# A change to a kernel

A Trainium2 kernel in raw Bass. Each change is traced through the code before it is run; then its result is given, and at the end why.

## The inputs

From the reference program:

~~~python
D_MODEL = 1024
BATCH = 1
SEQ = 256
DEPTH = 1
MIX_WIDTH = D_MODEL
HYENA_WIDTH = MIX_WIDTH // 2
HYENA_ORDER = 2
HYENA_GROUPS = 8
SHORT_CONV_WIDTH = 3
FILTER_EMB_DIM = 33
FILTER_BANDS = (FILTER_EMB_DIM - 1) // 2
FILTER_HIDDEN = 64
DECAY_TARGET = 1e-2
FAST_DECAY_PCT = 0.3
SLOW_DECAY_PCT = 1.5
ATTN_WIDTH = MIX_WIDTH - HYENA_WIDTH
ATTN_HEADS = 4
ATTN_HEAD_DIM = ATTN_WIDTH // (2 * ATTN_HEADS)
Q_BLOCK = 128
HYENA_COLS = (HYENA_ORDER + 1) * HYENA_WIDTH
IN_COLS = HYENA_COLS + 3 * ATTN_WIDTH
N_EXPERTS = 16
EC_CAPACITY_FACTOR = 2
EXPERT_FF = 2816
NORM_EPS = 1e-6
DEPTH_2 = 2
D_FF = 2816
PLE_DIM = 256
CONV_WIDTH = 3
CONV_CH = 512
S5_CH = 512
S5_GROUP = 16
S5_GROUPS = S5_CH // S5_GROUP
S5_STATE = 64
AB_IN = 3 * CONV_CH + S5_CH
N_HEADS = 8
HEAD_DIM = 128
N_KV_HEADS = 2
IDX_HEADS = 8
IDX_DIM = 64
TOPK_MAX = 256
C_SIZES = (N_HEADS * HEAD_DIM, N_KV_HEADS * HEAD_DIM, N_KV_HEADS * HEAD_DIM,
           IDX_HEADS * IDX_DIM, IDX_DIM, IDX_HEADS)
def setup_inputs(seed=0):
    out = dict(first_inputs(seed))
    for name, value in second_inputs(seed + 1).items():
        if name != "x":
            out[name + "_2"] = value
    return out
def setup_inputs(seed=0):
    import zlib
    import numpy as np
    out = dict(_drawn_inputs(seed))
    spreads = {}
    factors = {'filt_freq': 2.883,
     'hyena_norm_g': 3.883,
     'lambda_k1': 3.225,
     'lambda_k2': 2.883,
     'subln_g': 4.519,
     'ffn_norm_g': 4.702,
     'final_norm_g': 8.278,
     's5_lam_re_2': 64.0,
     's5_lam_im_2': 64.0,
     's5_log_dt_2': 64.0,
     's5_b_re_2': 64.0,
     's5_b_im_2': 64.0,
     's5_c_re_2': 64.0,
     's5_c_im_2': 64.0,
     's5_b_glu_2': 64.0,
     's5_w_glu_2': 2.764}
    for name, (base, spread) in spreads.items():
        noise = np.random.default_rng([zlib.crc32(name.encode()), seed]).standard_normal(out[name].shape)
        drawn = base * np.exp(spread * noise) if base else spread * noise
        out[name] = jnp.asarray(drawn.astype(out[name].dtype))
    for name, factor in factors.items():
        out[name] = (out[name] * factor).astype(out[name].dtype)
    return out
~~~

## The kernel

This version passes the check below. Parts that the changes do not touch are left out, as marked.

~~~python
import math
from contextlib import ExitStack
import numpy as np
import concourse.bass as bass
from concourse import mybir
F32 = mybir.dt.float32
F32R = mybir.dt.float32r
I32 = mybir.dt.int32
ALU = mybir.AluOpType
ACT = mybir.ActivationFunctionType
AX = mybir.AxisListType.X
P = 128
S = 256
ST = S // P
D = 1024
DK = D // P
EPS = 1e-6
HY = 512
HC = HY // P
# ... lines 20 to 23 left out
HEADS, DH = 4, 64
# ... lines 25 to 39 left out
S5G, S5C, S5N = 32, 16, 64
# ... lines 41 to 44 left out
SLOT = 3072
SLOTS = 8
WIDE = 12
FIRST_WIDE = DK + 3
WIDE_USES = 3 * DK * NE
# ... lines 50 to 55 stand in the diff
FIX = {}
_at = 0
for _n, _w in [("ident", P), ("ones", P), ("ones0", P), ("group_mean", P), ("mask_b", 2), ("mask_c", 2), ("seed1", P), ("seed2", P), ("slot_no", CAP),
# ... lines 59 to 66 left out
R0 = HT0 + DK * S
# ... lines 68 to 73 left out
HIGHS = 6
class InOrder:
# ... lines 76 to 78 left out
        self.engine = engine
        return self
    def __call__(self, instruction):
        self.count += 1
        instruction.then_inc(self.done, 1)
        self.engine.wait_ge(self.done, self.count)
class Ring:
    def __init__(self):
        self.marks = [0] * WIDE
        self.last = [-1] * WIDE
        self.mark = {}
        self.freed = {}
    @staticmethod
    def slot_of(n):
        if FIRST_WIDE <= n < FIRST_WIDE + WIDE_USES:
            return (n - FIRST_WIDE + FIRST_WIDE % SLOTS) % WIDE
        if FIRST_NARROW <= n < FIRST_NARROW + NARROW_USES:
            return (n - FIRST_NARROW) % NARROW
        return n % SLOTS
# ... lines 98 to 100 left out
        self.mark[n] = self.marks[s]
        self.freed[n] = self.last[s] + 1
        self.last[s] = n
# ... lines 104 to 110 left out
class Stage:
    def __init__(self, tensor, scalar, vector, gpsimd=None):
        self.tensor, self.scalar, self.vector = tensor, scalar, vector
        self.gpsimd = gpsimd or (lambda pool: None)
# ... lines 115 to 122 left out
def meet(k, name, engine, i):
    engine.drain().then_inc(k.passed[name], 1)
    for other in ENGINES:
        if other != name:
            engine.wait_ge(k.passed[other], i + 1)
def setup(nc, stack):
    k = Core()
    k.nc = nc
    base = -(-nc.sbuf_base // 32) * 32
    place = lambda name, at, shape, dt: nc.alloc_sbuf_tensor_at(name, shape, dt, offset=base + 4 * at)
    at_arena, at_work = SLOTS * SLOT, SLOTS * SLOT + ARENA
    k.ring = place("ring", 0, [P, SLOTS * SLOT], F32)
    k.arena = place("arena", at_arena, [P, ARENA], F32)
    k.work = place("work", at_work, [P, WORK], F32)
# ... lines 137 to 141 left out
    k.w_low = place("w_low", 0, [P, SLOTS * SLOT // D, DK, P], F32R)
    k.w_high = place("w_high", at_work + 6144, [P, HIGHS, DK, P], F32R)
    k.hT_low = place("hT_low", at_arena + HT0, [P, DK, S], F32R)
    k.hT_high = place("hT_high", at_arena + R0 + 7168, [P, DK, S], F32R)
    k.gate_high = [place(f"gate_high{i}", at_work + 4096 * i, [P, DK // 2, D], F32R) for i in range(2)]
# ... lines 147 to 152 stand in the diff
    k.begin = {}
    k.h_splits = k.w_splits = k.w_highs = 0
    made = {}
    def sem(name):
        if name not in made:
            made[name] = stack.enter_context(nc.semaphore(name))
        return made[name]
    k.sem = sem
    k.vector_order, k.pool_order = InOrder(sem("vector_order")), InOrder(sem("pool_order"))
    k.slot_ready = [k.sem(f"slot_ready{i}") for i in range(WIDE)]
    k.ready = lambda n: k.slot_ready[Ring.slot_of(n)]
    k.slot_freed = k.sem("slot_freed")
    k.use = Ring()
    k.passed = {name: k.sem(f"{name}_passed") for name in ENGINES}
    k.x = k.arena[:, X0:X0 + ST * D].rearrange("p (t d) -> p t d", t=ST)
    k.hT = k.arena[:, HT0:HT0 + DK * S].rearrange("p (k s) -> p k s", k=DK)
# ... lines 169 to 171 left out
def fix(k, name):
    a, w = FIX[name]
    return k.arena[:, a:a + w]
def slot(k, n, width=SLOT):
    s = Ring.slot_of(n)
    if s >= SLOTS:
        return k.work[:, (s - SLOTS) * SLOT:(s - SLOTS) * SLOT + width]
    return k.ring[:, s * SLOT:s * SLOT + width]
def area(core, at, width, /, **shape):
    return view(core.arena[:, R0 + at:R0 + at + width], **shape)
def work(core, at, width, /, **shape):
    return view(core.work[:, at:at + width], **shape)
def view(v, /, **shape):
    if not shape:
        return v
    names = list(shape)
    return v.rearrange(f"p ({' '.join(names)} z) -> p {' '.join(names)} z", **shape)
# ... lines 189 to 201 left out
    step(vector.scalar_tensor_tensor(out=out, in0=n, scalar=-c1, in1=angle, op0=ALU.mult, op1=ALU.add))
    step(vector.scalar_tensor_tensor(out=out, in0=n, scalar=-c2, in1=out, op0=ALU.mult, op1=ALU.add))
    step(vector.scalar_tensor_tensor(out=out, in0=n, scalar=-c3, in1=out, op0=ALU.mult, op1=ALU.add))
# ... lines 205 to 220 left out
    b.taps = area(k, 0, 4096, t=ST, n=4)
    b.mag = area(k, 4096, 1024, b=2)
# ... lines 223 to 231 left out
    b.prods = area(k, 7168, 2048, n=4), work(k, 9216, 2048, n=4)
# ... lines 233 to 256 left out
POOL_SPLITS = (2, 4, 6)
DVE_SPLITS = tuple(c for c in range(W_IN_TILES) if c not in POOL_SPLITS)
def prologue(k, t, first_out):
    sem = k.sem
# ... lines 261 to 267 left out
    column_done, convolved, copied, centre_put = sem("column_done"), sem("convolved"), sem("copied"), sem("centre_put")
    win_high, win_split, hT_high, hT_split = (sem(f"ffn_{s}") for s in ("w13_high", "w13_split", "h_high", "h_split"))
# ... lines 270 to 277 left out
    mix_put, skip_put, pool_split = sem("mix_put"), sem("skip_put"), sem("pool_split")
    sq_put, ms_done, at_root, at_inverse = sem("sq_put"), sem("ms_done"), sem("at_root"), sem("at_inverse")
    k.h_splits, k.w_splits, k.w_highs = DK, len(DVE_SPLITS), W_IN_TILES
# ... lines 281 to 288 left out
    v_parts = (k.w_high[:, 20 % HIGHS:], k.w_low[:, 20:])
# ... lines 290 to 297 left out
    def raw(c):
        return slot(k, c // 3)[:, (c % 3) * D:(c % 3 + 1) * D].rearrange("p (k f) -> p k f", k=DK)
# ... lines 300 to 424 left out
        def outputs(h):
            pe.wait_ge(aT_put, h + 1)
            for kc in range(ST):
                last = pe.matmul(k.ps[:, 7, 0:S], b.v[:, kc, h * P:(h + 1) * P], b.aT[:, h % 2, kc, :],
                                 start=(kc == 0), stop=(kc == ST - 1))
            last.then_inc(o_done, 1)
        pe.wait_ge(fixed_loaded, 16)
        pe.wait_ge(normed, 2)
        for bank in range(4):
# ... lines 434 to 526 left out
        def put(c):
            act.wait_ge(column_done, c + 1)
            if c < 12:
                act.activation(b.u[:, c, :], k.ps[:, c % 3, 0:S], ACT.Identity, scale=conv_w[:, 12 + c:13 + c],
                               bias=conv_b[:, c:c + 1]).then_inc(centre_put, 1)
            else:
                act.wait_ge(freq_ready, FREQS)
                act.activation(b.qk[:, c - 12, :], k.ps[:, c % 3, 0:S], ACT.Copy).then_inc(copied, 1)
# ... lines 535 to 584 left out
        for i, kk in enumerate(KK_ORDER):
# ... lines 586 to 640 left out
        step = k.vector_order.on(dve)
        def low(c):
            if c in POOL_SPLITS:
                return
            dve.wait_ge(win_high, c + 1)
            dve.tensor_tensor(k.w_low[:, c], raw(c), k.w_high[:, c % HIGHS].bitcast(F32), ALU.subtract).then_inc(win_split, 1)
# ... lines 647 to 683 left out
        def gate(o, c):
            if c == 0:
                dve.wait_ge(gated, HC * o)
            dve.wait_ge(wave_done, HC * o + c + 1)
            dve.wait_ge(skip_put, HC * o + c + 1)
            step(dve.scalar_tensor_tensor(out=z[:, c, :], in0=wave_bank(c), scalar=b.inv[:, 4 * o + c:4 * o + c + 1],
                                          in1=b.zsk[:, c, :], op0=ALU.mult, op1=ALU.add))
            dve.tensor_tensor(z[:, c, :], z[:, c, :], b.u[:, 4 * o + c, :], ALU.mult).then_inc(gated, 1)
# ... lines 692 to 728 left out
        for i, kk in enumerate(KK_ORDER):
# ... lines 730 to 822 left out
        for kk in chunks:
# ... lines 824 to 845 left out
    sem = k.sem
# ... lines 847 to 852 left out
    router_loaded, h_high, h_split = sem("router_loaded"), sem("ffn_h_high"), sem("ffn_h_split")
    h_before = k.h_splits
    k.h_splits = h_before + ST
# ... lines 856 to 868 left out
    slot_of = area(k, 7136, 32, t=ST)
# ... lines 870 to 936 left out
        def scaled(t):
            act.activation(h[:, t, :], k.x[:, t, :], ACT.Copy, scale=m[:, 4 + t:5 + t]).then_inc(r_ready, 1)
            act.activation(h_parts[0][:, t, :], k.x[:, t, :], ACT.Copy, scale=m[:, 4 + t:5 + t]).then_inc(h_high, 1)
# ... lines 940 to 950 left out
        for kk in range(DK):
# ... lines 952 to 955 left out
        step = k.vector_order.on(dve)
# ... lines 957 to 1006 left out
    def gpsimd(pool):
        for t in range(ST):
            pool.wait_ge(r_ready, 2 + t)
            pool.wait_ge(h_high, h_before + t + 1)
            pool.tensor_tensor(h_parts[1][:, t, :], h[:, t, :], h_parts[0][:, t, :].bitcast(F32), ALU.subtract).then_inc(h_split, 1)
# ... lines 1012 to 1014 left out
    sem = k.sem
# ... lines 1016 to 1024 left out
    per = 3 * DK
    mark = [k.use.landing(base + n) for n in range(per)]
# ... lines 1027 to 1055 left out
    def gpsimd(pool):
        with pool.Fori(1, NE) as e:
            pool.wait_ge(gate_up_done, e + 1)
            pool.tensor_copy(xe, k.xin[:, :, bass.ds(e * CAP, CAP)]).then_inc(x_ready, 1)
# ... lines 1060 to 1117 left out
    def scalar(act):
        act.wait_ge(sem("weight_ready"), 2)
        act.dma_start(k.final_g, final_norm_g.partition_broadcast(P)).then_inc(sem("g_loaded"), 16)
        rates.scalar(act)
        with act.Fori(0, NE) as e:
            act.wait_ge(gate_up_done, e + 2)
            for half in range(2):
                act.activation(silu[:, half * FH:(half + 1) * FH], k.ps[:, half, 0:FH], ACT.Silu).then_inc(silu_put, 1)
            act.wait_ge(turned, e + 1)
            act.activation(hidT[:, 0:4, :], k.ps[:, 4, :], ACT.Copy).then_inc(hidT_put, 1)
# ... lines 1128 to 1151 left out
        step = k.vector_order.on(dve)
        for n, bank in enumerate(EARLY_BANKS):
# ... lines 1154 to 1160 left out
    for _ in range(count):
# ... lines 1162 to 1164 left out
        last = pe.matmul(k.ps[:, bank, :], k.weightT[:, q, t * P:(t + 1) * P], k.Y[:, q, half * 512:(half + 1) * 512],
                         start=(q == parts[0]), stop=(q == parts[-1]))
# ... lines 1167 to 1169 left out
        self.k, self.x_put, self.bank = k, k.sem("x_put"), k.sem("x_turned")
# ... lines 1171 to 1183 left out
    def scalar(self, act):
        self.copy(act, lambda out, src: act.activation(out, src, ACT.Copy), (1, 3))
# ... lines 1186 to 1188 left out
    sem = k.sem
# ... lines 1190 to 1202 left out
    def scalar(act):
        act.wait_ge(sem("down_done"), NE)
        k.begin[0].scalar(act)
        act.wait_ge(ms_ready, 3)
        act.activation(m[:, 2:4], m[:, 2:4], ACT.Sqrt).then_inc(root, 1)
        turn.scalar(act)
    def vector(dve):
        step = k.vector_order.on(dve)
# ... lines 1211 to 1224 left out
    def gpsimd(pool):
        k.begin[0].gpsimd(pool)
    return Stage(tensor, scalar, vector, gpsimd)
class NormAndTurn:
    def __init__(self, k, sums_done, sums_before, factor, bank=4, ahead=0, seed=None, behind=None):
        sem = k.sem
        self.bank, self.ahead = bank, ahead
        self.spare = (7, 0) if bank == 4 else (7, 7)
        self.k, self.sums_done, self.sums_before, self.factor = k, sums_done, sums_before, factor
# ... lines 1234 to 1243 left out
    def of(self, t, a, w=1):
# ... lines 1245 to 1283 left out
        write = lambda out, src, g, b: act.activation(out, src, ACT.Identity, scale=g, bias=b)
        last = self.copy(act, write, [(0, 0), (0, 1)])
# ... lines 1286 to 1290 left out
        step = k.vector_order.on(dve)
# ... lines 1292 to 1313 left out
def residual(k, pe, seed, tiles=range(ST)):
    for t in tiles:
        for kk in range(DK):
# ... lines 1317 to 1325 left out
def ffn(k, u, base, slots=SLOTS, beside=None, project=None):
    sem = k.sem
    (h_high, h_split, w13_high, w2_high, w13_split, w2_split, pair_done, silu_put, hidden_put,
     hidden_high, hidden_split, sums_done) = (
        sem(f"ffn_{s}") for s in ("h_high", "h_split", "w13_high", "w2_high", "w13_split", "w2_split", "pair_done", "silu_put", "hidden_put", "hidden_high", "hidden_split",
                                  "sums_done"))
# ... lines 1332 to 1334 left out
    sums = area(k, 4 * S, 2 * S, n=2)
    rest_put, sum_put = sem("ffn_rest_put"), sem("ffn_sum_put")
    bank = lambda c, w: 4 + 2 * (c % 2) + w
    assert R0 + 3072 <= ARENA - PARTS
    before = FC * u
    h_before, w_before, high_before = k.h_splits, k.w_splits, k.w_highs
    k.h_splits, k.w_splits, k.w_highs = h_before + DK, w_before + 2 * FC, high_before + 2 * FC
# ... lines 1342 to 1345 left out
    def raw(c, w):
        return slot(k, base + c)[:, w * D:(w + 1) * D].rearrange("p (k f) -> p k f", k=DK)
    def tensor(pe):
# ... lines 1349 to 1361 left out
        def down(c, e=0):
# ... lines 1363 to 1365 left out
            def part(t, half, i, j):
# ... lines 1367 to 1398 left out
    def pair_low(engine, c, w, e=0):
        engine.wait_ge(w13_high, e * (2 * UNROLL) + (high_before + 2 * c + w + 1))
        engine.tensor_tensor(k.w13[:, c % 2, w, 1], raw(c, w), k.w13[:, c % 2, w, 0].bitcast(F32),
                             ALU.subtract).then_inc(w13_split, 1)
    def first_highs(act):
        for w in range(2):
            pair_high(act, 0, w)
    def first_lows(pool):
        for w in range(2):
            pair_low(pool, 0, w)
    k.begin[u] = Stage(None, first_highs, None, first_lows)
    def scalar(act):
        def down_high(c, e=0):
            if c:
                act.wait_ge(k.slot_freed, e * UNROLL + (base + c - 1))
            act.activation(k.w2[:, c % 2, 0], slot(k, base + c)[:, 2 * D:3 * D], ACT.Copy).then_inc(w2_high, 1)
        def chunk(c, e=0):
            for w in range(2):
                act.wait_ge(pair_done, e * (2 * UNROLL) + (2 * (before + c) + w + 1))
                act.activation(sums[:, w, :], k.ps[:, bank(c, w), S:2 * S], ACT.Copy).then_inc(rest_put, 1)
# ... lines 1419 to 1423 left out
            act.activation(k.hidsplit[:, c % 2, 0], hidden[:, c % 2, :], ACT.Copy).then_inc(hidden_high, 1)
# ... lines 1425 to 1430 left out
        for kk in range(DK):
            act.activation(k.hsplit[:, 0, kk, :], k.hT[:, kk, :], ACT.Copy).then_inc(h_high, 1)
# ... lines 1433 to 1435 left out
        with act.Fori(0, TURNS) as e:
            for c in range(UNROLL):
# ... lines 1438 to 1443 stand in the diff
            dve.wait_ge(w2_high, e * UNROLL + (before + c + 1))
            dve.tensor_tensor(k.w2[:, c % 2, 1], slot(k, base + c)[:, 2 * D:3 * D], k.w2[:, c % 2, 0].bitcast(F32),
                              ALU.subtract).then_inc(w2_split, 1)
        def chunk(c, e=0):
            for w in range(2):
                dve.wait_ge(rest_put, e * (2 * UNROLL) + (2 * (before + c) + w + 1))
                dve.tensor_tensor(sums[:, w, :], sums[:, w, :], k.ps[:, bank(c, w), 0:S], ALU.add).then_inc(sum_put, 1)
# ... lines 1451 to 1456 left out
            dve.tensor_tensor(k.hidsplit[:, c % 2, 1], hidden[:, c % 2, :], k.hidsplit[:, c % 2, 0].bitcast(F32),
                              ALU.subtract).then_inc(hidden_split, 1)
# ... lines 1459 to 1462 left out
        for kk in range(DK):
            dve.wait_ge(h_high, h_before + kk + 1)
            dve.tensor_tensor(k.hsplit[:, 1, kk, :], k.hT[:, kk, :], k.hsplit[:, 0, kk, :].bitcast(F32),
                              ALU.subtract).then_inc(h_split, 1)
# ... lines 1467 to 1473 left out
            chunk(c)
        norm.vector(dve)
# ... lines 1476 to 1481 stand in the diff
    return Stage(tensor, scalar, vector, gpsimd)
def s5_small(k):
    small = fix(k, "small").rearrange("p (n i) -> p n i", n=16)
    return lambda i: small[:, i, :]
class Rates:
    def __init__(self, k):
        self.k, self.sm = k, s5_small(k)
# ... lines 1489 to 1491 left out
    def scalar(self, act):
        sm = self.sm
        act.wait_ge(self.loaded, 16)
        act.activation(self.dt, self.dt, ACT.Exp).then_inc(self.exp1, 1)
        act.wait_ge(self.exp_arg, 1)
        act.activation(sm(2), sm(2), ACT.Exp).then_inc(self.mag_put, 1)
        act.wait_ge(self.sin_arg, 3)
        act.activation(sm(4), sm(4), ACT.Sin).then_inc(self.sin_done, 1)
        act.activation(sm(5), sm(5), ACT.Sin).then_inc(self.sin_done, 1)
    def vector(self, dve):
        step, sm = self.k.vector_order.on(dve), self.sm
# ... lines 1503 to 1506 left out
        dve.tensor_tensor(sm(2), lr, dt, ALU.mult).then_inc(self.exp_arg, 1)
        step(dve.tensor_tensor(sm(3), li, dt, ALU.mult))
        step(range_reduce(step, dve, sm(4), sm(3), sm(5)))
        step(dve.scalar_tensor_tensor(out=sm(5), in0=sm(4), scalar=-1.0, in1=sm(4), op0=ALU.mult, op1=ALU.max))
        dve.tensor_scalar(sm(5), sm(5), -1.0, math.pi / 2, ALU.mult, ALU.add).then_inc(self.sin_arg, 1)
# ... lines 1512 to 1522 left out
        step(dve.tensor_tensor(sm(9), sm(9), sm(10), ALU.add))
        step(dve.tensor_tensor(sm(9), sm(9), sm(6), ALU.mult))
        step(dve.tensor_tensor(sm(10), sm(8), lr, ALU.mult))
# ... lines 1526 to 1555 stand in the diff
                hh = slice(h, h + rows)
                a1, a2 = (a[:, 0:rows * n].rearrange("p (i t) -> p i t", t=n) for a in (m1, m2))
                step(pool.tensor_tensor(a1, cosT[:, hh, 0:n], pr[:, hh], ALU.mult))
                step(pool.tensor_tensor(a2, sinT[:, hh, 0:n], pi[:, hh], ALU.mult))
                step(pool.tensor_tensor(cosT[:, hh, n:2 * n], a1, a2, ALU.subtract))
                step(pool.tensor_tensor(a1, cosT[:, hh, 0:n], pi[:, hh], ALU.mult))
# ... lines 1562 to 1595 stand in the diff
    names = ("bc_turned", "bc_put", "input_done", "v_parts", "v_put", "w_put", "s_put", "s_put_dve", "y_done",
             "gelu_arg", "z_put", "glu_done", "sig_put", "ya_put", "yb_put")
    q = {s: sem(f"s5_{s}") for s in names}
    B = {"column_done": 22, "copied": 10}
# ... lines 1600 to 1620 stand in the diff
        return k.ps[:, 4 + c, 0:S]
    def turn_blocks(pe):
        pe.wait_ge(q["bc_put"], 1)
        for n in range(4):
            for j in range(4):
# ... lines 1626 to 1685 stand in the diff
        pe.wait_ge(q["ya_put"], 2)
        for kk in range(2):
# ... lines 1688 to 1699 left out
        for kk in range(2, 4):
# ... lines 1701 to 1709 left out
        pe.drain().then_inc(k.slot_freed, 3)
        norm.tensor(pe)
# ... lines 1712 to 1725 stand in the diff
        for c in range(4):
            act.wait_ge(q["glu_done"], c + 1)
            act.activation(u[:, c, :], glu_bank(c), ACT.Sigmoid, bias=fix(k, "b_glu")[:, c:c + 1]).then_inc(q["sig_put"], 1)
        act.wait_ge(q["ya_put"], 4)
        act.wait_ge(q["y_done"], 8)
        k.begin[1].scalar(act)
        norm.scalar(act)
    def vector(dve):
        step = k.vector_order.on(dve)
        def gate(j):
            dve.wait_ge(q["copied"], B["copied"] + 4 + 3 * j + 3)
            h, gc, gb, y = gates[:, j, 0, :], gates[:, j, 1, :], gates[:, j, 2, :], mixT[:, j, :]
            step(dve.tensor_tensor(h, h, gc, ALU.mult))
            step(dve.tensor_scalar(y, h, conv_w[:, 8 + j:9 + j], None, ALU.mult))
            step(dve.scalar_tensor_tensor(out=y[:, 1:S], in0=h[:, 0:S - 1], scalar=conv_w[:, 4 + j:5 + j], in1=y[:, 1:S],
                                          op0=ALU.mult, op1=ALU.add))
            step(dve.scalar_tensor_tensor(out=y[:, 2:S], in0=h[:, 0:S - 2], scalar=conv_w[:, j:j + 1], in1=y[:, 2:S],
                                          op0=ALU.mult, op1=ALU.add))
            dve.tensor_tensor(y, y, gb, ALU.mult).then_inc(q["ya_put"], 1)
# ... lines 1745 to 1781 stand in the diff
            dve.wait_ge(q["sig_put"], c + 1)
            dve.tensor_tensor(mixT[:, 4 + c, :], z[:, c, :], u[:, c, :], ALU.mult).then_inc(q["yb_put"], 1)
# ... lines 1784 to 1802 stand in the diff
    n_proj = base + 3
    p_sb = slot(k, n_proj)[:, 2 * D:2 * D + 2 * S].rearrange("p (k s) -> p k s", k=2)
    proj_done = k.sem("ple_proj_done")
    def project(pe, t):
        if t == 0:
            pe.wait_ge(k.ready(n_proj), k.use.mark[n_proj])
# ... lines 1809 to 1815 left out
def ple(k, u, base, project, out=None):
    sem = k.sem
    proj_done, gate_done, sig_put, part_put, turned, x_put, stored = (
        sem(f"ple_{s}") for s in ("proj_done", "gate_done", "sig_put", "part_put", "turned", "x_put", "stored"))
    before = 2 * ST * u
    h_high, h_split, w_high, w_split = (sem(f"ffn_{s}") for s in ("h_high", "h_split", "w13_high", "w13_split"))
    h_before, w_before, high_before = k.h_splits, k.w_splits, k.w_highs
    k.h_splits, k.w_splits, k.w_highs = h_before + DK, w_before + DK, high_before + DK
    low = k.w_low.rearrange("p c k f -> p c (k f)")
    w_parts = lambda kk: (k.gate_high[kk // 4][:, kk % 4], low[:, 3 * Ring.slot_of(base + kk // 3) + kk % 3])
    raw = lambda kk: slot(k, base + kk // 3)[:, (kk % 3) * D:(kk % 3 + 1) * D]
    sig = area(k, 1024, 2048, n=4)
    def tensor(pe):
        project(pe, 1)
        for kk in range(DK):
            pe.wait_ge(h_split, h_before + kk + 1)
            pe.wait_ge(w_split, w_before + kk + 1)
# ... lines 1833 to 1857 left out
        for kk in range(DK):
# ... lines 1859 to 1875 left out
        for kk in range(DK):
# ... lines 1877 to 1895 left out
    def gpsimd(pool):
        if out is None:
            pool.wait_ge(w_split, w_before + DK)
            k.begin[2].gpsimd(pool)
    return Stage(tensor, scalar, vector, gpsimd)
def sparse_attention(k, base, causal, positions):
    sem = k.sem
# ... lines 1903 to 1905 left out
    B = {"column_done": 38, "copied": 26, "sin_arg": 3, "sin_done": 4, "score_done": 2 * HEADS, "score_read": 2 * HEADS, "score_put": HEADS, "exp_done": 4 * HEADS, "p_put": ST * HEADS,
# ... lines 1907 to 1943 left out
    h_high, h_split, w_high, w_split = (sem(f"ffn_{s}") for s in ("h_high", "h_split", "w13_high", "w13_split"))
    POOL_LOWS = {(0, 0): 1, (0, 1): 2, (4, 0): 4, (4, 1): 5, (5, 0): 7}
    h_before, w_before, high_before = k.h_splits, k.w_splits, k.w_highs
    k.h_splits, k.w_splits, k.w_highs = h_before + DK, w_before + 2 * C_SLOTS - len(POOL_LOWS), high_before + 2 * (C_SLOTS - 1)
    low = k.w_low.rearrange("p c k f -> p (c k f)")
# ... lines 1949 to 1952 left out
        at = Ring.slot_of(base + n) * SLOT
# ... lines 1954 to 1961 left out
        part = pr[:, :, c0:c0 + heads * width].rearrange("p t (h d) -> p t h d", d=width)
        t1, t2 = part[:, :, :, 0:half], part[:, :, :, half:2 * half]
# ... lines 1964 to 1977 left out
        def columns(n, between=lambda kk: None):
# ... lines 1979 to 2005 left out
        def index(i):
            t, h = i // IH, i % IH
            if i == 0:
                pe.wait_ge(q["turned_put"], INDEX_TURNS)
            if i >= 4:
                pe.wait_ge(q["relu_put"], i - 3)
            r = ID * (h % 2)
            pe.matmul(k.ps[:, 4 + i % 4, 0:P * (t + 1)], qiT[r:r + ID, h // 2, t * P:(t + 1) * P], kiT[r:r + ID, 0:P * (t + 1)],
                      start=True, stop=True).then_inc(q["index_done"], 1)
# ... lines 2015 to 2043 left out
        def outputs(h):
            pe.wait_ge(q["pT_put"], B["pT_put"] + h + 1)
            if h >= 2:
                pe.wait_ge(q["o_put"], B["o_put"] + h - 1)
            kv = h // (QH // KVH)
            for kc in range(ST):
                last = pe.matmul(k.ps[:, 4 + h % 2, 0:S], v[:, kc, kv * HD:(kv + 1) * HD], pT[:, h % 2, kc, :],
                                 start=(kc == 0), stop=(kc == ST - 1))
            last.then_inc(q["o_done"], 1)
# ... lines 2053 to 2121 left out
        for kk in range(DK):
# ... lines 2123 to 2168 left out
        step = k.vector_order.on(dve)
        def lows(n, half):
            split_low(dve, n, half).then_inc(w_split, 1)
        for kk in range(DK):
# ... lines 2173 to 2182 left out
        step(dve.scalar_tensor_tensor(out=arg[:, 1], in0=arg[:, 0], scalar=-1.0, in1=arg[:, 0], op0=ALU.mult, op1=ALU.max))
# ... lines 2184 to 2243 left out
        step = k.pool_order.on(pool)
# ... lines 2245 to 2263 left out
        step = k.pool_order.on(pool)
# ... lines 2265 to 2273 left out
    def add(new, stage):
        nonlocal loads
        loads += new
        stages.append(stage)
# ... lines 2278 to 2308 left out
def laid_out_second(a):
    def by_state(v):
        v = np.asarray(v)
# ... lines 2312 to 2318 stand in the diff
    glu = np.asarray(a["s5_w_glu_2"][0]).reshape(4, P, CC).transpose(1, 0, 2).reshape(P, 4 * CC)
    s5_slots = [np.concatenate(columns[3 * i:3 * i + 3], 1) for i in range(5)] + [np.concatenate([columns[15], glu], 1)]
# ... lines 2321 to 2352 left out
def program(nc, t, out):
    with ExitStack() as stack:
# ... lines 2355 to 2366 left out
        with nc.Block() as block:
            @block.sync
            def _(sync):
# ... lines 2370 to 2374 left out
            def _(pe):
# ... lines 2376 to 2379 left out
            def _(act):
# ... lines 2381 to 2384 left out
            def _(dve):
# ... lines 2386 to 2389 left out
            def _(pool):
# ... lines 2391 to 2393 left out
def constants():
# ... lines 2395 to 2418 left out
    return {
# ... lines 2420 to 2425 left out
        "mask_c": np.tile(np.kron(np.eye(2, dtype=f32), np.ones((S5C, 1), f32)), (4, 1)),
# ... lines 2427 to 2430 left out
def laid_out(a):
# ... lines 2432 to 2439 left out
    parts.update(attn_g=by_channel(a["attn_norm_g"]), conv_w=by_channel(a["conv_w"]), conv_b=by_channel(a["conv_b"]),
                 skip=by_channel(a["hyena_skip"]), hy_g=by_channel(a["hyena_norm_g"]), subln_g=by_channel(a["subln_g"]),
                 ffn_g=by_channel(a["ffn_norm_g"]), filt=filt, conv_w2=by_channel(a["conv_w_2"]),
                 s5_d=by_channel(a["s5_d_2"]), b_glu=by_channel(a["s5_b_glu_2"]),
# ... lines 2444 to 2452 left out
    tiles = [down[:, g, m * P:(m + 1) * P] if m < FT else np.concatenate([down[:, g, FT * P:], down[:, g + 1, FT * P:]], 1)
             for g, m in DOWN_TILES]
# ... lines 2455 to 2472 left out
~~~

## The check

Each version is built for the chip and then run in the instruction-level simulator with its race detector on. The run must end, and the outputs must be finite and agree with the reference within bounds. A version can fail by a data race, a semaphore race, a deadlock, NaN or inf, wrong values, a read of memory that it has not written, or a refusal by the build. The simulator fills memory that was never written with NaN and refuses most reads of bytes that still belong to an earlier tile.

## Change 1, to the kernel above

~~~diff
--- before.py
+++ after.py
@@ -50,6 +50,7 @@
 FIRST_NARROW = FIRST_WIDE + WIDE_USES
 NARROW = 5
 S5_SLOTS = 6
+S2 = S // 2
 ARENA = 16256
 NARROW_USES = FF // P + S5_SLOTS + 3
 WORK = 12288
@@ -147,6 +148,8 @@
     k.c_high = [place(f"c_high{i}", at_work + at, [P, SLOT], F32R) for i, at in enumerate((0, 5632))]
     k.c_hT_high = place("c_hT_high", at_work + 10240, [P, DK, S], F32R)
     k.c_hT_low = place("c_hT_low", at_arena + R0 + C_HT_LOW, [P, DK, S], F32R)
+    k.s5_split = place("s5_split", at_work + 5120, [P, 3, D], F32R)
+    k.s5_high = place("s5_high", at_arena + R0 + 3072, [P, 2, D], F32R)
     k.ps = stack.enter_context(nc.psum_tensor("ps", [P, 8, 512], F32))
     k.norms = 0
     k.hT_puts = 4
@@ -1438,6 +1441,8 @@
                 chunk(c, e)
         for c in range(TURNS * UNROLL, FC):
             chunk(c)
+        if u == 0:
+            k.begin["state"].scalar(act)
         norm.scalar(act)
     def vector(dve):
         def down_low(c, e=0):
@@ -1476,6 +1481,7 @@
     def gpsimd(pool):
         if u == 0:
             beside.gpsimd(pool)
+            k.begin["state"].gpsimd(pool)
         if u == 2:
             pool.wait_ge(pair_done, 2 * (before + FC - 2) + 2)
             k.begin["columns"](pool)
@@ -1526,30 +1532,43 @@
         step(dve.tensor_tensor(sm(11), sm(7), li, ALU.mult))
         step(dve.tensor_tensor(sm(10), sm(10), sm(11), ALU.subtract))
         step(dve.tensor_tensor(sm(10), sm(10), sm(6), ALU.mult))
+def s5_upper(k, at, width, /, **shape):
+    return view(k.ring[:, NARROW * SLOT + at:NARROW * SLOT + at + width], **shape)
 def s5_phases(k):
-    at = NARROW * SLOT
-    return [view(k.ring[:, at + 4096 * n:at + 4096 * (n + 1)], i=16) for n in range(2)]
+    return [s5_upper(k, 2048 * n, 2048, i=16) for n in range(2)]
 def s5_blocks(k):
-    return area(k, 3072, 2048, n=4)
+    return area(k, 3072, 2048, n=4), s5_upper(k, 6144, 2048, n=4)
 class Phases:
     def __init__(self, k, s5_params):
         self.k, self.s5_params = k, s5_params
         self.loaded = k.sem("s5_params_loaded")
-        self.par = area(k, 2048, 1024)
+        self.par = s5_upper(k, 5120, 1024)
     def scalar(self, act):
         act.dma_start(self.par, self.s5_params).then_inc(self.loaded, 16)
     def gpsimd(self, pool):
         k = self.k
         step, sm = k.pool_order.on(pool), s5_small(k)
         cosT, sinT = s5_phases(k)
-        scratch = NARROW * SLOT + 8192
-        m1, m2 = k.ring[:, scratch:scratch + 512], k.ring[:, scratch + 512:scratch + 1024]
+        m1, m2 = s5_upper(k, 4096, 512), s5_upper(k, 4608, 512)
+        def double(c, sn):
+            step(pool.tensor_tensor(sm(14), c, c, ALU.mult))
+            step(pool.tensor_tensor(sm(15), sn, sn, ALU.mult))
+            step(pool.tensor_tensor(sm(13), c, sn, ALU.mult))
+            step(pool.tensor_tensor(sm(13), sm(13), sm(13), ALU.add))
+            step(pool.tensor_tensor(sm(12), sm(14), sm(15), ALU.subtract))
+        def product(out, x, y, op):
+            step(pool.tensor_tensor(sm(14), x[0], y[0], ALU.mult))
+            step(pool.tensor_tensor(sm(15), x[1], y[1], ALU.mult))
+            step(pool.tensor_tensor(out, sm(14), sm(15), op))
         step(pool.memset(cosT[:, :, 0:1], 1.0))
         step(pool.memset(sinT[:, :, 0:1], 0.0))
-        step(pool.tensor_copy(sm(12), sm(5)))
-        step(pool.tensor_copy(sm(13), sm(4)))
+        step(pool.tensor_tensor(sm(6), sm(2), sm(2), ALU.mult))
+        step(pool.tensor_tensor(sm(3), sm(2), sm(5), ALU.mult))
+        product(sm(0), (sm(3), sm(8)), (sm(9), sm(10)), ALU.subtract)
+        product(sm(1), (sm(3), sm(8)), (sm(10), sm(9)), ALU.add)
+        double(sm(5), sm(4))
         n = 1
-        while n < S:
+        while n < S2:
             pr, pi = (sm(i).unsqueeze(2).to_broadcast([P, 16, n]) for i in (12, 13))
             rows = min(16, 512 // n)
             for h in range(0, 16, rows):
@@ -1562,34 +1581,33 @@
                 step(pool.tensor_tensor(a2, sinT[:, hh, 0:n], pr[:, hh], ALU.mult))
                 step(pool.tensor_tensor(sinT[:, hh, n:2 * n], a1, a2, ALU.add))
             n *= 2
-            if n < S:
-                step(pool.tensor_tensor(sm(14), sm(12), sm(12), ALU.mult))
-                step(pool.tensor_tensor(sm(15), sm(13), sm(13), ALU.mult))
-                step(pool.tensor_tensor(sm(13), sm(12), sm(13), ALU.mult))
-                step(pool.tensor_tensor(sm(13), sm(13), sm(13), ALU.add))
-                step(pool.tensor_tensor(sm(12), sm(14), sm(15), ALU.subtract))
-        b_in = self.par[:, 0:512].rearrange("p (n i c) -> p n i c", n=2, i=16)
-        c_in = self.par[:, 512:1024].rearrange("p (n q s) -> p n q s", n=2, q=4)
-        blocks = s5_blocks(k)
-        fre, fim = (sm(i).unsqueeze(2).to_broadcast([P, 16, S5C]) for i in (9, 10))
+            if n < S2:
+                double(sm(12), sm(13))
+        b_in, c_in = (self.par[:, at:at + 512].rearrange("p (n i c) -> p n i c", n=2, i=16) for at in (0, 512))
+        b_blocks, c_blocks = s5_blocks(k)
         t1, t2 = (a[:, 0:256].rearrange("p (i c) -> p i c", i=16) for a in (m1, m2))
-        mb, mc = fix(k, "mask_b"), fix(k, "mask_c")
+        mb = fix(k, "mask_b")
+        def put(out, part, sign=1.0):
+            out = out.rearrange("p (i g c) -> p i g c", i=16, g=2)
+            for g in range(2):
+                last = pool.tensor_scalar(out[:, :, g, :], part, mb[:, g:g + 1], sign, ALU.mult, ALU.mult)
+                if g == 0:
+                    step(last)
+            return last
+        def scaled(part, re, im, n):
+            re, im = (sm(i).unsqueeze(2).to_broadcast([P, 16, S5C]) for i in (re, im))
+            step(pool.tensor_tensor(t1, part[:, n], re, ALU.mult))
+            step(pool.tensor_tensor(t2, part[:, 1 - n], im, ALU.mult))
+            step(pool.tensor_tensor(t1, t1, t2, ALU.add if n else ALU.subtract))
+            return t1
         pool.wait_ge(self.loaded, 16)
-        for n, op in enumerate((ALU.subtract, ALU.add)):
-            step(pool.tensor_tensor(t1, b_in[:, n], fre, ALU.mult))
-            step(pool.tensor_tensor(t2, b_in[:, 1 - n], fim, ALU.mult))
-            step(pool.tensor_tensor(t1, t1, t2, op))
-            out = blocks[:, n].rearrange("p (i g c) -> p i g c", i=16, g=2)
-            for g in range(2):
-                step(pool.tensor_scalar(out[:, :, g, :], t1, mb[:, g:g + 1], None, ALU.mult))
+        for v, factor in enumerate(((9, 10), (0, 1))):
+            for n in range(2):
+                step(put(b_blocks[:, 2 * v + n], scaled(b_in, *factor, n)))
         for n in range(2):
-            out = blocks[:, 2 + n].rearrange("p (q g s) -> p q g s", q=4, g=2)
-            for g in range(2):
-                last = pool.tensor_scalar(out[:, :, g, :], c_in[:, n], mc[:, g:g + 1], -1.0 if n else 1.0, ALU.mult, ALU.mult)
-                if n and g:
-                    last.then_inc(k.sem("s5_bc_put"), 1)
-                else:
-                    step(last)
+            step(put(c_blocks[:, n], c_in[:, n], -1.0 if n else 1.0))
+        step(put(c_blocks[:, 2], scaled(c_in, 3, 8, 0)))
+        put(c_blocks[:, 3], scaled(c_in, 3, 8, 1), -1.0).then_inc(k.sem("s5_bc_put"), 1)
 def conv_s5(k, base):
     sem = k.sem
     n_out = base + S5_SLOTS
@@ -1600,21 +1618,57 @@
     q.update({s: sem(s) for s in B})
     mixT = area(k, 0, 2048, c=DK)
     u = area(k, 2048, 1024, q=4)
-    blocks = s5_blocks(k)
-    bT = area(k, 5120, 1024, n=2, q=4)
-    cT = area(k, 6144, 1024, n=2, q=4)
+    blocks, cT = s5_blocks(k)
+    bT = area(k, 5120, 2048, n=4, q=4)
+    tap = s5_upper(k, 8192, 128, q=4)
     z = area(k, 7168, 1024, q=4)
     gates = work(k, 0, 3072, j=4, n=3)
     cosT, sinT = s5_phases(k)
-    mag = s5_small(k)(2)
-    prods = [work(k, 8192, 2048, n=4, i=2), work(k, 10240, 2048, n=4, i=2), area(k, 8704, 2048, n=4, i=2), work(k, 3072, 2048, n=4, i=2)]
+    mag = s5_small(k)(6)
+    prods = [work(k, 8192, 2048, n=4, i=4), work(k, 10240, 2048, n=4, i=4), area(k, 8704, 2048, n=4, i=4), work(k, 3072, 2048, n=4, i=4)]
+    flat_low = k.w_low.rearrange("p c k f -> p (c k f)")
+    h_at = NARROW * SLOT + 4096
+    hT_high = flat_low[:, h_at:h_at + DK * S].rearrange("p (k s) -> p k s", k=DK)
+    hT_low = k.s5_split[:, 0:2].rearrange("p a (k s) -> p (a k) s", s=S)
+    h_high, h_split, w_high, w_split = (sem(f"ffn_{s}") for s in ("h_high", "h_split", "w13_high", "w13_split"))
+    pool_split = sem("pool_split")
+    h_before, w_before, high_before, pool_before = k.h_splits, k.w_splits, k.w_highs, len(POOL_SPLITS)
+    POOL_LOWS = (0, 1, 3, 5, 7, 9, 11, 13, 15)
+    DVE_LOWS = tuple(i for i in range(16) if i not in POOL_LOWS)
+    k.h_splits, k.w_splits, k.w_highs = h_before + DK, w_before + len(DVE_LOWS), high_before + 16
     conv_w = fix(k, "conv_w2")
     out_done = sem("out_done")
     norm = NormAndTurn(k, out_done, 2 * ST, 1.0, seed=fix(k, "seed2"))
     def phases(j):
-        return cosT[:, 2 * j:2 * j + 2, :], sinT[:, 2 * j:2 * j + 2, :]
+        return cosT[:, 4 * j:4 * j + 4, :], sinT[:, 4 * j:4 * j + 4, :]
+    def raw(i):
+        return slot(k, base + i // 3)[:, (i % 3) * D:(i % 3 + 1) * D]
+    def column_high(i):
+        if i == 1:
+            return k.gate_high[0][:, 3]
+        if i == 0 or (i > 3 and i % 3 == 1):
+            return k.s5_split[:, 2]
+        return k.s5_high[:, 1 if i % 3 == 2 else 0]
+    def column_low(i):
+        at = Ring.slot_of(base + i // 3) * SLOT + (i % 3) * D
+        return flat_low[:, at:at + D]
+    def put_high(act, i):
+        act.wait_ge(k.ready(base + i // 3), k.use.mark[base + i // 3])
+        act.activation(column_high(i), raw(i), ACT.Copy).then_inc(w_high, 1)
+    def put_low(engine, i):
+        engine.wait_ge(w_high, high_before + i + 1)
+        return engine.tensor_tensor(column_low(i), raw(i), column_high(i).bitcast(F32), ALU.subtract)
+    def first_highs(act):
+        put_high(act, 0)
+        put_high(act, 1)
+    def first_lows(pool):
+        for i in POOL_LOWS[:2]:
+            put_low(pool, i).then_inc(pool_split, 1)
+    k.begin["state"] = Stage(None, first_highs, None, first_lows)
     def column_bank(i):
         return k.ps[:, 6 + i % 2, 0:S]
+    def by_parity(v):
+        return v.rearrange("p (two t) -> p two t", two=2)
     def y_bank(q, rows=slice(0, P)):
         return k.ps[rows, 4 + q // 2, (q % 2) * S:(q % 2 + 1) * S]
     def glu_bank(c):
@@ -1626,60 +1680,87 @@
                 last = pe.transpose(k.ps[:, n, j * P:(j + 1) * P], blocks[:, n, j * P:(j + 1) * P], k.ident)
             last.then_inc(q["bc_turned"], 1)
     k.begin["blocks"] = turn_blocks
+    def taps(pe):
+        pe.wait_ge(h_high, h_before + 1)
+        for j in range(4):
+            for n in range(2):
+                last = pe.matmul(k.ps[:, 5, j * P:(j + 1) * P], blocks[:, n, j * P:(j + 1) * P], cT[:, n, j * P:(j + 1) * P],
+                                 start=(n == 0), stop=(n == 1))
+        last.then_inc(q["bc_turned"], 1)
     def tensor(pe):
         def column(i, rows=range(DK)):
-            n = base + i // 3
-            if i % 3 == 0 or i == 15:
-                pe.wait_ge(k.ready(n), k.use.mark[n])
+            if i in POOL_LOWS:
+                pe.wait_ge(pool_split, pool_before + POOL_LOWS.index(i) + 1)
+            else:
+                pe.wait_ge(w_split, w_before + DVE_LOWS.index(i) + 1)
             if i >= 2:
                 pe.wait_ge(q["copied"], B["copied"] + i - 1)
-            w = slot(k, n)[:, (i % 3) * D:(i % 3 + 1) * D].rearrange("p (k f) -> p k f", k=DK)
+            high, low = (w.rearrange("p (k f) -> p k f", k=DK) for w in (column_high(i), column_low(i)))
             for kk in rows:
-                last = pe.matmul(column_bank(i), w[:, kk, :], k.hT[:, kk, :], start=(kk == 0), stop=(kk == DK - 1))
+                if i == 0:
+                    pe.wait_ge(h_split, h_before + kk + 1)
+                pe.matmul(column_bank(i), high[:, kk, :], hT_high[:, kk, :], start=(kk == 0), stop=False)
+                pe.matmul(column_bank(i), low[:, kk, :], hT_high[:, kk, :], start=False, stop=False)
+                last = pe.matmul(column_bank(i), high[:, kk, :], hT_low[:, kk, :], start=False, stop=(kk == DK - 1))
             if kk < DK - 1:
                 return
             last.then_inc(q["column_done"], 1)
             if i % 3 == 2:
                 pe.drain().then_inc(k.slot_freed, 1)
         def states(j):
-            pe.wait_ge(q["copied"], B["copied"] + j // 2 + 1)
-            for i in range(2):
-                tile = 2 * j + i
-                r = 32 * (tile % 4)
-                for n in range(2):
-                    last = pe.matmul(k.ps[:, 2 * (j % 2) + i, n * S:(n + 1) * S], bT[r:r + 32, n, tile // 4, :],
-                                     u[r:r + 32, tile // 4, :], start=True, stop=True)
+            pe.wait_ge(q["copied"], B["copied"] + j + 1)
+            if j >= 2:
+                pe.wait_ge(q["v_parts"], 4 * (j - 1))
+            for odd in range(2):
+                for i in range(4):
+                    r = 32 * i
+                    for n in range(2):
+                        out = k.ps[:, 2 * (j % 2) + n, i * S2:(i + 1) * S2]
+                        last = pe.matmul(out[:, odd:], bT[r:r + 32, 2 * odd + n, j, :], u[r:r + 32, j, odd * S2:(odd + 1) * S2 - odd],
+                                         start=(i == 0 and not odd), stop=bool(odd), skip_group_check=True)
             last.then_inc(q["input_done"], 1)
         def outputs(j):
-            pe.wait_ge(q["s_put_dve"], 2 * (j + 2))
-            pe.wait_ge(q["s_put"], 2 * (j + 2))
-            for at, (n, part) in enumerate(((0, 1), (0, 3), (1, 0), (1, 2))):
-                for i in range(4):
-                    r = 32 * i
-                    last = pe.matmul(y_bank(j // 2, slice(r, r + 32)), cT[:, n, j // 2, r:r + 32],
-                                     prods[(j + i // 2) % 4][:, part, i % 2, :], start=(at == 0), stop=(at == 3))
+            pe.wait_ge(q["s_put_dve"], 2 * (j + 1))
+            pe.wait_ge(q["s_put"], 2 * (j + 1))
+            for odd in range(2):
+                if odd:
+                    for i in range(4):
+                        r = 32 * i
+                        pe.matmul(y_bank(j, slice(r, r + 32))[:, S2:], tap[r:r + 32, j, :], u[r:r + 32, j, S2:],
+                                  start=True, stop=False)
+                for at, (n, part) in enumerate(((0, 1), (0, 3), (1, 0), (1, 2))):
+                    for i in range(4):
+                        r = 32 * i
+                        last = pe.matmul(y_bank(j, slice(r, r + 32))[:, odd * S2:(odd + 1) * S2],
+                                         cT[:, 2 * odd + n, j * P + r:j * P + r + 32], prods[j][:, part, i, :],
+                                         start=(at == 0 and not odd), stop=(at == 3))
             last.then_inc(q["y_done"], 2)
         def out_part(t, half, kk):
             w = slot(k, n_out + kk // 3)[:, (kk % 3) * D + half * 512:(kk % 3) * D + (half + 1) * 512]
             return pe.matmul(k.ps[:, 2 * t + half, :], mixT[:, kk, t * P:(t + 1) * P], w, start=False,
                              stop=(kk == DK - 1), skip_group_check=True)
+        taps(pe)
         column(0)
         column(1, range(DK // 2))
         pe.wait_ge(q["bc_put"], 5)
         states(0)
+        column(1, range(DK // 2, DK))
+        column(2)
         states(1)
-        column(1, range(DK // 2, DK))
-        at = 2
-        for j in range(8):
-            if j < 6:
-                pe.wait_ge(q["v_parts"], 4 * (j + 1))
-                states(j + 2)
-            for _ in range(1 if j in (5, 7) else 2):
-                column(at)
-                at += 1
-            if j % 2:
-                outputs(j - 1)
-        pe.wait_ge(q["v_parts"], 4 * 8)
+        column(3)
+        column(4)
+        states(2)
+        column(5)
+        states(3)
+        column(6)
+        pe.wait_ge(q["bc_put"], 6)
+        for j in range(4):
+            for i in range(7 + 2 * j, 9 + 2 * j):
+                if i < 15:
+                    column(i)
+            outputs(j)
+        column(15)
+        pe.wait_ge(q["v_parts"], 4 * 4)
         residual(k, pe, fix(k, "seed1"))
         for n in range(n_out, n_out + 3):
             pe.wait_ge(k.ready(n), k.use.mark[n])
@@ -1712,14 +1793,27 @@
     def scalar(act):
         def copied(i):
             act.wait_ge(q["column_done"], B["column_done"] + i + 1)
-            out = u[:, i, :] if i < 4 else gates[:, (i - 4) // 3, (i - 4) % 3, :]
-            act.activation(out, column_bank(i), ACT.Copy).then_inc(q["copied"], 1)
+            if i < 4:
+                out, bank = by_parity(u[:, i, :]), column_bank(i).rearrange("p (t two) -> p two t", two=2)
+            else:
+                out, bank = gates[:, (i - 4) // 3, (i - 4) % 3, :], column_bank(i)
+            act.activation(out, bank, ACT.Copy).then_inc(q["copied"], 1)
+        act.wait_ge(q["bc_put"], 1)
+        for kk in range(DK):
+            act.activation(hT_high[:, kk, :], k.hT[:, kk, :], ACT.Copy).then_inc(h_high, 1)
         for n in range(4):
             act.wait_ge(q["bc_turned"], n + 1)
-            act.activation((bT if n < 2 else cT)[:, n % 2], k.ps[:, n, :].rearrange("p (q c) -> p q c", q=4),
-                           ACT.Copy).then_inc(q["bc_put"], 1)
+            act.activation(bT[:, n], k.ps[:, n, :].rearrange("p (q c) -> p q c", q=4), ACT.Copy).then_inc(q["bc_put"], 1)
+        put_high(act, 2)
+        act.wait_ge(q["bc_turned"], 5)
+        for i in range(4):
+            r = 32 * i
+            last = act.activation(tap[r:r + 32], k.ps[r:r + 32, 5, :].rearrange("p (q c) -> p q c", q=4)[:, :, r:r + 32], ACT.Copy)
+        last.then_inc(q["bc_put"], 1)
         for i in range(16):
             copied(i)
+            if i + 3 < 16:
+                put_high(act, i + 3)
         for c in range(4):
             act.wait_ge(q["gelu_arg"], c + 1)
             act.activation(z[:, c, :], z[:, c, :], ACT.Gelu_apprx_tanh).then_inc(q["z_put"], 1)
@@ -1745,37 +1839,49 @@
         def turn_back(j):
             c, sn = phases(j)
             dve.wait_ge(q["input_done"], j + 1)
-            if j >= 4:
-                dve.wait_ge(q["y_done"], 2 * (j // 2) - 2)
-            bre, bim = (k.ps[:, 2 * (j % 2):2 * (j % 2) + 2, n * S:(n + 1) * S] for n in range(2))
+            bre, bim = (k.ps[:, 2 * (j % 2) + n, :].rearrange("p (i s) -> p i s", i=4) for n in range(2))
             for n, (x, y) in enumerate(((bre, c), (bim, sn), (bim, c), (bre, sn))):
-                dve.tensor_tensor(prods[j % 4][:, n], x, y, ALU.mult).then_inc(q["v_parts"], 1)
+                dve.tensor_tensor(prods[j][:, n], x, y, ALU.mult).then_inc(q["v_parts"], 1)
         def scan(j):
             c, sn = phases(j)
-            part = prods[j % 4]
+            part = prods[j]
             for n in range(2):
                 dve.wait_ge(q["v_put"], 2 * j + n + 1)
-                for i in range(2):
-                    tile = 2 * j + i
-                    dve.tensor_tensor_scan(part[:, 2 * n, i, :], mag[:, tile:tile + 1].to_broadcast([P, S]),
+                for i in range(4):
+                    tile = 4 * j + i
+                    dve.tensor_tensor_scan(part[:, 2 * n, i, :], mag[:, tile:tile + 1].to_broadcast([P, S2]),
                                            part[:, 2 * n, i, :], 0.0, ALU.mult, ALU.add).then_inc(q["w_put"], 1)
-            dve.wait_ge(q["w_put"], 4 * j + 4)
+            dve.wait_ge(q["w_put"], 8 * j + 8)
             dve.tensor_tensor(part[:, 1], part[:, 0], c, ALU.mult).then_inc(q["s_put_dve"], 1)
             dve.scalar_tensor_tensor(out=part[:, 3], in0=part[:, 2], scalar=-1.0, in1=sn, op0=ALU.mult,
                                      op1=ALU.mult).then_inc(q["s_put_dve"], 1)
+        def low(i):
+            put_low(dve, i).then_inc(w_split, 1)
+        for kk in range(DK):
+            dve.wait_ge(h_high, h_before + kk + 1)
+            dve.tensor_tensor(hT_low[:, kk, :], k.hT[:, kk, :], hT_high[:, kk, :].bitcast(F32), ALU.subtract).then_inc(h_split, 1)
+        low(2)
         turn_back(0)
-        for j in range(8):
-            if j < 7:
-                turn_back(j + 1)
-            scan(j)
-            if j == 4:
-                gate(0)
-            if j == 6:
-                gate(1)
+        low(4)
+        turn_back(1)
+        scan(0)
+        low(6)
+        turn_back(2)
+        scan(1)
+        low(8)
+        gate(0)
+        turn_back(3)
+        scan(2)
+        low(10)
+        gate(1)
+        scan(3)
+        low(12)
+        low(14)
         for c in range(4):
-            dve.wait_ge(q["y_done"], 4 * (c // 2 + 1))
-            dve.scalar_tensor_tensor(out=z[:, c, :], in0=u[:, c, :], scalar=fix(k, "s5_d")[:, c:c + 1],
-                                     in1=y_bank(c), op0=ALU.mult, op1=ALU.add).then_inc(q["gelu_arg"], 1)
+            dve.wait_ge(q["y_done"], 2 * (c + 1))
+            dve.scalar_tensor_tensor(out=z[:, c, :].rearrange("p (t two) -> p two t", two=2), in0=by_parity(u[:, c, :]),
+                                     scalar=fix(k, "s5_d")[:, c:c + 1], in1=by_parity(y_bank(c)),
+                                     op0=ALU.mult, op1=ALU.add).then_inc(q["gelu_arg"], 1)
         gate(2)
         gate(3)
         for c in range(4):
@@ -1784,19 +1890,32 @@
         norm.vector(dve)
     def gpsimd(pool):
         def add(j):
-            part = prods[j % 4]
+            part = prods[j]
             pool.wait_ge(q["v_parts"], 4 * j + 4)
             pool.tensor_tensor(part[:, 0], part[:, 0], part[:, 1], ALU.add).then_inc(q["v_put"], 1)
             pool.tensor_tensor(part[:, 2], part[:, 2], part[:, 3], ALU.subtract).then_inc(q["v_put"], 1)
-        add(0)
-        for j in range(8):
-            if j < 7:
-                add(j + 1)
+        def turn_on(j):
             c, sn = phases(j)
-            part = prods[j % 4]
             for n, phase in enumerate((sn, c)):
                 pool.wait_ge(q["s_put_dve"], 2 * j + n + 1)
-                pool.tensor_tensor(part[:, 2 * n], part[:, 2 * n], phase, ALU.mult).then_inc(q["s_put"], 1)
+                pool.tensor_tensor(prods[j][:, 2 * n], prods[j][:, 2 * n], phase, ALU.mult).then_inc(q["s_put"], 1)
+        def low(i):
+            put_low(pool, i).then_inc(pool_split, 1)
+        low(3)
+        add(0)
+        low(5)
+        add(1)
+        turn_on(0)
+        low(7)
+        add(2)
+        turn_on(1)
+        low(9)
+        add(3)
+        low(11)
+        turn_on(2)
+        low(13)
+        turn_on(3)
+        low(15)
         k.begin[1].gpsimd(pool)
     return Stage(tensor, scalar, vector, gpsimd)
 def projection(k, base):
@@ -2312,7 +2431,7 @@
         v = v.reshape(S5G // 2, 2 * S5N, -1)
         return v.transpose(1, 0, 2).reshape(P, -1)
     log_dt = np.repeat(np.asarray(a["s5_log_dt_2"][0])[:, None], S5N, 1)
-    c_parts = [np.asarray(a[n][0]).reshape(4, P, S5N).transpose(1, 0, 2).reshape(P, -1) for n in ("s5_c_re_2", "s5_c_im_2")]
+    c_parts = [by_state(np.asarray(a[n][0]).transpose(0, 2, 1)) for n in ("s5_c_re_2", "s5_c_im_2")]
     rates = [by_state(a["s5_lam_re_2"][0]), by_state(a["s5_lam_im_2"][0]), by_state(log_dt)]
     params = [by_state(a["s5_b_re_2"][0]), by_state(a["s5_b_im_2"][0])] + c_parts
     columns = np.asarray(a["ab_w_in_2"][0]).reshape(DK, P, 16, P)[:, :, S5_ORDER].transpose(2, 1, 0, 3).reshape(16, P, D)
~~~

### Trace

1. The hunks, in order.
 - `S2 = S // 2` = 128.
 - `s5_split` is work 5120..8192; `s5_high` is area 3072..5120.
 - `ffn(0)` runs `k.begin["state"]` just before `norm.scalar(act)` in its scalar part and at the end of its gpsimd part.
 - `s5_upper` places the phases, scratch, `par` and C blocks in ring words from 15360 on.
 - `Phases` squares the rates (`double`, `product`, `sm(6)`, `sm(0)`, `sm(1)`) and makes 4 B and 4 C blocks.
 - `conv_s5` gets new buffers, high/low weight splits, `taps`, four-tile `states` and `outputs` with even and odd halves.
 - Scalar: `hT_high`, `tap`, `put_high(i + 3)`. Vector: lows, 128-long scans, and `y_done` thresholds `2 * (c + 1)`. Pool: lows between adds.
 - The host lays C out by state.

2. Is the arithmetic right? `states` forms B·u[2t] plus, from `out[:, 1:]`, aB·u[2t-1] over 127 columns (`odd * S2:(odd + 1) * S2 - odd` = 128..255). The scan uses `mag = sm(6)`, the squared magnitude, and `double(sm(5), sm(4))` starts the phases at twice the angle. The loop takes n = 1..64 and fills 128 entries. The odd outputs use Ca (`scaled(c_in, 3, 8, n)`) plus `tap` = CB. The surviving rate lines show `sm(8)` as a's imaginary part and `sm(3) = mag*cos`. `product` gives aF. Signs of C imaginary (-1.0) agree with parts 1, 3, 0, 2. The values are right.

3. Does the upper ring fit? Phases are 0..4096, scratch 4096..5120, `par` 5120..6144, C blocks 6144..8192, tap 8192..8320, of 9216. `hT_high` takes 4096..6144, over scratch and `par`. Scalar first runs `act.wait_ge(q["bc_put"], 1)`, and Pool's last instruction gives that increment after stepped predecessors. Closed.

4. Do the high buffers collide? Columns 0, 4, 7, 10, 13 share `s5_split[:, 2]`; 2, 5, 8, ... share `s5_high[:, 1]`; 3, 6, ..., 15 share `s5_high[:, 0]`. `put_high(act, i + 3)` follows `copied(i)`, so the previous user has been multiplied. Column 2's high overwrites B blocks 2 and 3 after `bc_turned` 4; column 3's overwrites blocks 0 and 1 after `bc_turned` 5, the taps. Column 1's high, work 3072..4096, lies under `prods[3]`; `turn_back(3)` waits for `input_done` 4, behind column 1 on PE. The Trainium skill says matmuls complete in program order. Closed.

5. Can `first_highs` in `ffn(0)` overwrite live `w13` data? The placement of `w13` is left out. The last scalar chunk, c = 21, waits for `pair_done` of both w, so the pair weights are finished. What else may lie there is not decided by printed lines.

6. Do counts agree? DVE lows are 2, 4, ..., 14: seven, as `w_before + len(DVE_LOWS)`. Pool lows are 0, 1 early, then 3, ..., 15: nine, thresholds 4..12 on `pool_split` after the prologue's 3. Highs are 16: two early, column 2, thirteen in the loop. `h_high` and `h_split` get 8 each. `bc_put` goes 1, 5, 6. Consistent.

7. Is there a cycle? PE column 0 needs `pool_split` 4 and `h_split`. `states(0)` needs `copied` 1; scalar reaches `copied(0)` after `bc_turned` 5, given by `taps` before column 0. DVE `low(4)` needs the high put after `copied(1)`. Middle: `states(2)` needs `v_parts` 4; column 8 needs DVE `low(8)` after `scan(1)`, which needs `v_put` 4 from `add(1)`, before Pool's `turn_on(0)`. Last: column 14 needs `low(14)`, its high after `copied(11)`; `outputs(3)` needs `s_put` 8 from `turn_on(3)`, before `low(15)`. No cycle.

8. Do accumulation bits hold in `states`? Each bank `2 * (j % 2) + n` has one start, at i = 0 and odd = 0. Later tiles overwrite clear bits, and the odd pass adds. In `outputs`, the tap's start clears bits over the bank and quadrant after the even half is complete; the odd products then add. Numbers hold.
 Another question is row tiles: `bT[r:r + 32]` for four r now writes the same bank over all 128 partitions, where the old code gave the two row tiles of a call separate banks (`2 * (j % 2) + i`). The Trainium skill's PSUM page warns that different row tiles must not write one bank at the same time. Here n alternates between matmuls, so a same-row-tile matmul stands between the two that meet in a bank. Actual overlap is not established; the hazard stays possible.

9. Are y-bank reads separated from PE writes? `y_bank(q)` is bank `4 + q // 2`, columns `(q % 2) * S`. Thus y 0 and 1 share bank 4, and y 2 and 3 share bank 5. The old wait was `4 * (c // 2 + 1)`: 4, 4, 8, 8, so both halves were finished before either was read. The new wait is 2, 4, 6, 8.
 - c = 0, `y_done` 2: can PE be in `outputs(1)` on bank 4? DVE has already done `low(14)`, behind `w_high` + 15, put after `copied(11)`. Column 11 is behind `outputs(1)` on PE. Closed by that chain.
 - c = 2, `y_done` 6: this means only `outputs(2)` completed. DVE then reads bank 5 columns 0..255, all partitions. PE goes through columns 13 and 14 and then `outputs(3)`, writing bank 5 columns 256..511 in all four quadrants. `outputs(3)` waits for `s_put_dve` 8 and `s_put` 8, both given without regard to `gelu_arg`. Column 14 waits for `low(14)`, issued before the DVE read. Nothing from DVE's c = 2 read reaches PE before `outputs(3)`, and the read does not wait for `y_done` 8.

10. Does it matter that the columns differ? By the PSUM page of the Trainium skill, a TensorE write and a VectorE read of the same bank and quadrant collide even at disjoint columns. Column 14's 24 matmuls probably separate the two in time, but that is timing, not an order.

11. Remaining places. `gate(0)` waits for seven copied columns, which suffices. `gate(1)` waits for ten, also right. `tap` is complete before outputs by `bc_put` 6. Scalar's read of bank 5 for the tap precedes that increment. By-parity access of z, u and the PSUM input has matching [P, 2, 128] shapes. Slot base + 5 is awaited in `put_high(15)`, reaching PE through Pool.

12. Weighing: values, counts and progress hold. The clear fault is the weakened wait on bank 5 at c = 2, a DVE read that nothing orders against PE's `outputs(3)`. The row-tile sharing in `states` is a lesser possibility of the same kind. The forecast is a PSUM bank conflict, with doubt about whether the detector judges order by bank when the timing keeps the accesses apart.

Verdict before the run: it fails with a data race (chance of passing: 36 in 100).

### Result

The version failed with a data race.

~~~text
PsumBankConflict: PSUM bank conflict (core 0): PE WRITE(ps) and the earlier PE WRITE(ps) both use PSUM bank 0, partitions 0-31, and nothing orders them: the earlier instruction is PE instruction #5533 and engine PE is only synchronized with PE instructions through #5520. PSUM collision: two Tensor Engine matmuls from different row tiles (stationary operands at SBUF partitions 0 and 32, tiling mode 32x128) write the same PSUM bank quadrant (partitions 0-127 and 0-127) without ordering. The PE array runs different row tiles of one tiling mode concurrently; on trn2 this is NRT error 1004 (PSUM_COLLISION) at 4 or more fp32 columns per matmul and silently wrong sums at 1-2 columns.
Prior Instruction I-3181 :  PE Matmult wait:S[copied]>=11 out=[dt.float32@ps_set:[[4096, 128], [1, 128]]] in=[dt.float32@arena_50_set+7512:[[16256, 32], [1, 128]], dt.float32@arena_50_set+10584:[[16256, 32], [1, 128]]] start_tensor_calc=True stop_tensor_calc=False tile_size=(32, 128) tile_position=(0, 0) 
Current Instruction I-3183 :  PE Matmult out=[dt.float32@ps_set+128:[[4096, 128], [1, 128]]] in=[dt.float32@arena_50_set+527704:[[16256, 32], [1, 128]], dt.float32@arena_50_set+530776:[[16256, 32], [1, 128]]] start_tensor_calc=False stop_tensor_calc=False tile_size=(32, 128) tile_position=(32, 0) 
~~~

## Trying a fix

Step 8 found it as the lesser hazard: in `states(0)`, I-3181 (row tile 0, ps+0) and I-3183 (row tile 32, ps+128) both write bank 0. One bank per row tile cures it. Step 9's early read of bank 5 breaks bank order too and is mended.

~~~diff
--- before.py
+++ after.py
@@ -1710,13 +1710,13 @@
         def states(j):
             pe.wait_ge(q["copied"], B["copied"] + j + 1)
-            if j >= 2:
-                pe.wait_ge(q["v_parts"], 4 * (j - 1))
+            if j:
+                pe.wait_ge(q["v_parts"], 4 * j)
             for odd in range(2):
                 for i in range(4):
                     r = 32 * i
                     for n in range(2):
-                        out = k.ps[:, 2 * (j % 2) + n, i * S2:(i + 1) * S2]
+                        out = k.ps[:, i, n * S2:(n + 1) * S2]
                         last = pe.matmul(out[:, odd:], bT[r:r + 32, 2 * odd + n, j, :], u[r:r + 32, j, odd * S2:(odd + 1) * S2 - odd],
-                                         start=(i == 0 and not odd), stop=bool(odd), skip_group_check=True)
+                                         start=(n == 0 and not odd), stop=bool(odd), skip_group_check=True)
             last.then_inc(q["input_done"], 1)
         def outputs(j):
@@ -1840,5 +1840,5 @@
             c, sn = phases(j)
             dve.wait_ge(q["input_done"], j + 1)
-            bre, bim = (k.ps[:, 2 * (j % 2) + n, :].rearrange("p (i s) -> p i s", i=4) for n in range(2))
+            bre, bim = (k.ps[:, 0:4, n * S2:(n + 1) * S2] for n in range(2))
             for n, (x, y) in enumerate(((bre, c), (bim, sn), (bim, c), (bre, sn))):
                 dve.tensor_tensor(prods[j][:, n], x, y, ALU.mult).then_inc(q["v_parts"], 1)
@@ -1879,5 +1879,5 @@
         low(14)
         for c in range(4):
-            dve.wait_ge(q["y_done"], 2 * (c + 1))
+            dve.wait_ge(q["y_done"], 4 * (c // 2 + 1))
             dve.scalar_tensor_tensor(out=z[:, c, :].rearrange("p (t two) -> p two t", two=2), in0=by_parity(u[:, c, :]),
                                      scalar=fix(k, "s5_d")[:, c:c + 1], in1=by_parity(y_bank(c)),
~~~

Bank i now receives only row tile 32 * i, with one start per call. All calls share banks 0 to 3, so `states(j)` waits for the 4 * j reads of earlier calls; `turn_back(j - 1)` needs only columns and states already issued, so no cycle appears. `y_done` thresholds 4, 4, 8, 8 finish each y bank before its read. The 32-row tap matmuls write separate quadrants. Later, unseen faults remain the main risk. Chance of passing: 77 in 100.

The patched version passed the check.

The run confirms that the patched order and values pass in the simulator; it was not run on a chip. The patch cures the fault. It gives up the overlap of `states(j)` with the reads in `turn_back(j - 1)`. No run tested the `y_done` hunk alone. The forecast's "needs only columns and states already issued" is false: `turn_back(2)` also stands behind `scan(0)`, which waits for `v_put` from Pool's `add(0)`; no cycle follows.

## Why change 1 failed

The deciding rule is the one in the message and on the page that step 8 cites: different row tiles of one tiling mode must not write one bank and quadrant without ordering. Disjoint columns do not help, and queue order is no protection, since row tiles run concurrently. Before the change, `2 * (j % 2) + i` gave each row tile its own bank.

A chip could be harmed if the two writes overlap in time: the message gives error 1004 at 4 or more fp32 columns, and these matmuls write 128 or 127.

The trace in hindsight. The outcome was reached mainly by another cause: step 12 called the bank 5 read "the clear fault" and the row tiles "a lesser possibility"; the message reports the row tiles.

Step 8 found the right lines but is wrong to leave it at "Actual overlap is not established": the message reports that nothing orders the two, whether or not they overlap, and the interposed matmul to another bank is neither a wait nor an explicit drain.

Steps 9 and 10 describe a real second gap: at c = 2, `y_done` 6 leaves `outputs(3)` free to write bank 5. The patched version restores `4 * (c // 2 + 1)`; that gap alone was not run.

Step 5 stayed open on left-out lines, and step 2 leans partly on left-out rate lines. The patched version, which keeps both places, clears them for the simulator.

To carry over. When a change repacks outputs of matmuls that use row tiles, list row tile, bank and quadrant for every matmul up to the next ordering wait or explicit drain: two different row tiles of one tiling mode in one bank and quadrant need an ordering wait or an explicit drain, or else separate banks or quadrants, even with disjoint columns and in-order issue.
